# A change to a kernel

A Trainium2 kernel in Tile. Each change is traced through the code before it is run; then its result is given, and at the end why.

## The inputs

From the reference program:

~~~python
D_MODEL = 2048
BATCH = 1
SEQ = 256
DEPTH = 1
N_Q_HEADS = 32
N_KV_HEADS = 4
GROUP = N_Q_HEADS // N_KV_HEADS
HEAD_DIM = 64
ATTN_WIDTH = N_Q_HEADS * HEAD_DIM
KV_WIDTH = N_KV_HEADS * HEAD_DIM
WINDOW = 128
BLOCK = 128
NEG_INF = -1e30
N_BUCKETS = 32
MAX_DISTANCE = 128
LRU_WIDTH = D_MODEL
LRU_BLOCKS = 16
LRU_BLOCK_W = LRU_WIDTH // LRU_BLOCKS
CONV_WIDTH = 4
LRU_C = 8.0
D_FF = 4 * D_MODEL
EPS = 1e-6
IN_SPLITS = (LRU_WIDTH, LRU_WIDTH, ATTN_WIDTH, KV_WIDTH, KV_WIDTH, D_MODEL, D_MODEL)
IN_WIDTH = sum(IN_SPLITS)
kernel_name = "hybrid_rglru_swa_sink_sqrelu_adaln"
_drawn_inputs = setup_inputs
def setup_inputs(seed: int = 0) -> dict:
    key = jax.random.key(seed)
    ks = jax.random.split(key, 24)
    f32 = jnp.float32
    L, D = DEPTH, D_MODEL
    def nrm(k, shape, scale):
        return jax.random.normal(k, shape, f32) * scale
    a_c = jax.random.uniform(ks[12], (L, LRU_WIDTH), f32, 0.9, 0.999)
    a0 = a_c ** (1.0 / LRU_C)
    lam = jnp.log(a0) - jnp.log1p(-a0)
    return {
        "x": nrm(ks[0], (BATCH, SEQ, D), 1.0),
        "c": nrm(ks[1], (BATCH, D), 1.0),
        "w_ada": nrm(ks[2], (L, D, 6 * D), 0.5 * D ** -0.5),
        "b_ada": nrm(ks[3], (L, 6 * D), 0.02),
        "norm1_g": 1.0 + nrm(ks[4], (L, D), 0.02),
        "w_in": nrm(ks[5], (L, D, IN_WIDTH), D ** -0.5),
        "conv_w": nrm(ks[6], (L, CONV_WIDTH, LRU_WIDTH), CONV_WIDTH ** -0.5),
        "conv_b": nrm(ks[7], (L, LRU_WIDTH), 0.02),
        "lru_wa": nrm(ks[8], (L, LRU_BLOCKS, LRU_BLOCK_W, LRU_BLOCK_W), LRU_BLOCK_W ** -0.5),
        "lru_ba": nrm(ks[9], (L, LRU_WIDTH), 0.02),
        "lru_wx": nrm(ks[10], (L, LRU_BLOCKS, LRU_BLOCK_W, LRU_BLOCK_W), LRU_BLOCK_W ** -0.5),
        "lru_bx": nrm(ks[11], (L, LRU_WIDTH), 0.02),
        "lru_lambda": lam,
        "w_lru_out": nrm(ks[13], (L, LRU_WIDTH, D), LRU_WIDTH ** -0.5),
        "w_attn_out": nrm(ks[14], (L, ATTN_WIDTH, D), ATTN_WIDTH ** -0.5),
        "attn_sinks": nrm(ks[15], (L, N_Q_HEADS), 1.0),
        "rel_bias": nrm(ks[16], (N_BUCKETS, N_Q_HEADS), 0.5),
        "w_out": nrm(ks[17], (L, D, D), D ** -0.5),
        "norm2_g": 1.0 + nrm(ks[18], (L, D), 0.02),
        "w_ff1": nrm(ks[19], (L, D, D_FF), D ** -0.5),
        "w_ff2": nrm(ks[20], (L, D_FF, D), D_FF ** -0.5),
        "final_g": 1.0 + nrm(ks[21], (D,), 0.02),
    }
def setup_inputs(seed=0):
    import zlib
    import numpy as np
    out = dict(_drawn_inputs(seed))
    spreads = {}
    factors = {'norm1_g': 8.0,
     'conv_b': 5.788,
     'lru_wa': 2.769,
     'lru_ba': 44.347,
     'lru_bx': 8.0,
     'attn_sinks': 44.551,
     'rel_bias': 3.551,
     'norm2_g': 16.76,
     'final_g': 7.754}
    for name, (base, spread) in spreads.items():
        noise = np.random.default_rng([zlib.crc32(name.encode()), seed]).standard_normal(out[name].shape)
        drawn = base * np.exp(spread * noise) if base else spread * noise
        out[name] = __import__('jax').numpy.asarray(drawn.astype(out[name].dtype))
    for name, factor in factors.items():
        out[name] = (out[name] * factor).astype(out[name].dtype)
    return out
~~~

## The kernel

This version passes the check below.

~~~python
import math
from contextlib import ExitStack
import numpy as np
import concourse.bass as bass
import concourse.tile as tile
from concourse import mybir
from concourse._compat import with_exitstack
F32 = mybir.dt.float32
F32R = mybir.dt.float32r
AF = mybir.ActivationFunctionType
ALU = mybir.AluOpType
PSUM = bass.MemoryType.PSUM
DRAM = bass.MemoryType.DRAM
P = 128
T = 256
KT = 16
NH = 32
HD = 64
NEG = -1e30
EPS = 1e-6
F_K, F_V, F_Q, F_LX, F_LG, F_GA, F_GB = 0, 2, 4, 20, 36, 52, 68
W_IN_ORDER = (list(range(48, 50)) + list(range(50, 52)) + list(range(32, 48)) + list(range(0, 16))
              + list(range(16, 32)) + list(range(52, 68)) + list(range(68, 84)))
RAW_BUFS, WH_BUFS, WCH = 4, 3, 1024
LAG, CC, CG, CV, CS = 2, 1, .6, .3, 2.5
SSD = 4
LAG, CC, CG, CV, CS = 2, 1.0, 0.6, 0.3, 2.5
ADA_LAST, QUIET_OUT, QUIET_FF1 = 0.3, 2, 3
LOOK, CREDIT, Z_FROM, ADA_RATE, ADA_FIRST = 2, 2.3, 12, 0.45, 0.85
PASSES = [(0, 2, 56), (2, 6, 56), (6, 10, 40)]
NATIVE = {(2, u) for u in range(0, 56, 16)}
NATIVE_REST = set()
ADA_ORDER = ([j + KT * s for j in range(KT) for s in (0, 1)] + [KT * s + j for s in (2, 4, 3, 5) for j in range(KT)])
def _done(f):
    return max([k1 for k0, k1, n in PASSES if f < n], default=0)
V_BADA, V_G1, V_CW, V_CB, V_BA, V_BX, V_LAM, V_G2, V_GF, V_C, V_SINK = (
    0, 96, 112, 176, 192, 208, 224, 240, 256, 272, 288)
NV = 288 + 2 * NH
@with_exitstack
def hybrid_layer(ctx: ExitStack, tc: tile.TileContext, x, xt, wada, w_p, w_r, w_f, vec, lruw, relb,
                 onehot, maskc, ident, out):
    nc = tc.nc
    te, ve, se = nc.tensor, nc.vector, nc.scalar
    cp = ctx.enter_context(tc.tile_pool(name="cp", bufs=1))
    wp = ctx.enter_context(tc.tile_pool(name="wp", bufs=2))
    kp = ctx.enter_context(tc.tile_pool(name="kp", bufs=49))
    tp = ctx.enter_context(tc.tile_pool(name="tp", bufs=9))
    sp = ctx.enter_context(tc.tile_pool(name="sp", bufs=2))
    pg = ctx.enter_context(tc.tile_pool(name="pg", bufs=4, space=PSUM))
    pa = ctx.enter_context(tc.tile_pool(name="pa", bufs=4, space=PSUM))
    dp = ctx.enter_context(tc.tile_pool(name="dp", bufs=1, space=DRAM))
    cnt = [0]
    def nm(s):
        cnt[0] += 1
        return f"{s}{cnt[0]}"
    def pair(dt=F32):
        return kp.tile([P, 2, T], dt, tag="k2", name=nm("k"))
    def tmp(shape=(P, 2, T), dt=F32):
        return tp.tile(list(shape), dt, tag="t2", name=nm("t"))
    def bank(shape):
        return pa.tile(list(shape), F32, tag="pa", name=nm("pa"))
    vc = cp.tile([P, NV], F32, name="vc")
    nc.sync.dma_start(out=vc, in_=vec)
    idt = cp.tile([P, P], F32, name="idt")
    nc.sync.dma_start(out=idt, in_=ident)
    xtok = {}
    for b in range(2):
        for q in range(4):
            xtok[b, q] = kp.tile([P, 512], F32, tag="k2", name=nm("xt"))
            nc.sync.dma_start(out=xtok[b, q], in_=xt[b, :, q * 512:(q + 1) * 512])
    ones = cp.tile([P, P], F32, name="ones")
    ve.memset(ones, 1.0)
    eps = cp.tile([P, 1], F32, name="eps")
    ve.memset(eps, EPS)
    def rstd_cols(ss):
        st = sp.tile([P, 8], F32, tag="st", name=nm("st"), bufs=2)
        v, s, r, q = st[:, 0:2], st[:, 2:4], st[:, 4:6], st[:, 6:8]
        ve.tensor_scalar(out=v, in0=ss, scalar1=1.0 / 2048, scalar2=EPS, op0=ALU.mult, op1=ALU.add)
        se.activation(s, v, AF.Sqrt)
        ve.reciprocal(out=r, in_=s)
        ve.scalar_tensor_tensor(out=q, in0=r, scalar=-0.5, in1=r, op0=ALU.mult, op1=ALU.mult)
        ve.tensor_tensor(out=q, in0=q, in1=v, op=ALU.mult)
        ve.scalar_tensor_tensor(out=r, in0=q, scalar=1.5, in1=r, op0=ALU.add, op1=ALU.mult)
        return r
    def rstd_of(accsq):
        ps = bank([P, 2])
        for b in range(2):
            te.matmul(ps[:, b:b + 1], lhsT=accsq[:, b * P:(b + 1) * P], rhs=ones[:, 0:1], start=True, stop=True)
        r = rstd_cols(ps)
        dg = tmp([P, T])
        for b in range(2):
            ve.tensor_scalar(out=dg[:, b * P:(b + 1) * P], in0=idt, scalar1=r[:, b:b + 1], scalar2=None,
                             op0=ALU.mult)
        pr = bank([P, T])
        te.matmul(pr, lhsT=ones, rhs=dg, start=True, stop=True)
        rs = sp.tile([P, T], F32, tag="rs", name=nm("rs"), bufs=1)
        se.activation(rs, pr, AF.Copy)
        return rs
    def sumsq(asq, xt, first):
        if first:
            se.activation(asq, xt, AF.Square)
        else:
            q = tmp([P, T])
            se.activation(q, xt, AF.Square)
            ve.tensor_tensor(out=asq, in0=asq, in1=q, op=ALU.add)
    def split(src, bias=None):
        hl = pair(F32R)
        if bias is None:
            se.activation(hl[:, 0], src, AF.Copy)
            ve.tensor_tensor(out=hl[:, 1], in0=src, in1=hl[:, 0].bitcast(F32), op=ALU.subtract)
        else:
            se.activation(hl[:, 0], src, AF.Identity, bias=bias)
            ve.scalar_tensor_tensor(out=hl[:, 1], in0=src, scalar=bias, in1=hl[:, 0].bitcast(F32),
                                    op0=ALU.add, op1=ALU.subtract)
        return hl
    def w_dma(src, n):
        raw = wp.tile([P, 2048], F32, tag="raw", name=nm("rw"), bufs=RAW_BUFS)
        nc.sync.dma_start(out=raw[:, :n], in_=src)
        return raw, n
    def w_split(raw, n):
        parts = []
        for o in range(0, n, WCH):
            c = min(WCH, n - o)
            wh = wp.tile([P, WCH], F32R, tag="wh", name=nm("wh"), bufs=WH_BUFS)
            se.activation(wh[:, :c], raw[:, o:o + c], AF.Copy)
            wl = wp.tile([P, WCH], F32R, tag="wl", name=nm("wl"), bufs=WH_BUFS)
            ve.tensor_tensor(out=wl[:, :c], in0=raw[:, o:o + c], in1=wh[:, :c].bitcast(F32), op=ALU.subtract)
            parts.append((wh, wl))
        return parts
    def w_load(src, n):
        return w_split(*w_dma(src, n))
    def gemm(parts, o, acts):
        ps = pg.tile([P, T], F32, tag="pg", name=nm("pg"))
        n = len(acts)
        for k, hl in enumerate(acts):
            e = (o + k) * P
            wh, wl = parts[e // WCH]
            w = slice(e % WCH, e % WCH + P)
            te.matmul(ps, lhsT=wh[:, w], rhs=hl[:, 0], start=k == 0, stop=False)
            te.matmul(ps, lhsT=wh[:, w], rhs=hl[:, 1], start=False, stop=False)
            te.matmul(ps, lhsT=wl[:, w], rhs=hl[:, 0], start=False, stop=k == n - 1)
        return ps
    def gemm_native(raw, o, k0, k1):
        ps = pg.tile([P, T], F32, tag="pg", name=nm("pg"))
        for k in range(k0, k1):
            e = (o + k - k0) * P
            te.matmul(ps, lhsT=raw[:, e:e + P], rhs=xs[k // 2][:, k % 2], start=k == k0, stop=k == k1 - 1)
        return ps
    full = [0]
    sc = cp.tile([P, KT], F32, name="sc")
    tc.keep_in_program_order(se.activation(sc, vc[:, V_C:V_C + KT], AF.Sigmoid))
    ve.tensor_tensor(out=sc, in0=sc, in1=vc[:, V_C:V_C + KT], op=ALU.mult)
    tc.keep_in_program_order(se.activation(tmp([P, 1]), ones[:, 0:1], AF.Sqrt))
    scr = cp.tile([P, KT * P], F32, name="scr")
    for q in range(4):
        pc = bank([P, 512])
        dg = tmp([P, 512])
        ve.tensor_tensor(out=dg.rearrange("p (k f) -> p k f", k=4), in0=idt[:, None, :].broadcast_to((P, 4, P)),
                         in1=sc[:, 4 * q:4 * q + 4, None].broadcast_to((P, 4, P)), op=ALU.mult)
        te.matmul(pc, lhsT=ones, rhs=dg, start=True, stop=True)
        se.activation(scr[:, q * 512:(q + 1) * 512], pc, AF.Copy)
    ssq = sp.tile([P, 2, 4], F32, tag="ssq", name="ssq", bufs=1)
    ss1 = sp.tile([P, 2], F32, tag="ss1", name="ss1", bufs=1)
    for b in range(2):
        for q in range(4):
            xq = xtok[b, q]
            if b == 0:
                ve.tensor_tensor_reduce(out=tmp([P, 512]), in0=xq, in1=xq, scale=1.0, scalar=0.0, op0=ALU.mult,
                                        op1=ALU.add, accum_out=ssq[:, b, q:q + 1])
            else:
                se.activation(tmp([P, 512]), xq, AF.Square, accum_out=ssq[:, b, q:q + 1])
    ve.tensor_reduce(out=ss1, in_=ssq, axis=mybir.AxisListType.X, op=ALU.add)
    rs1 = rstd_cols(ss1)
    xs = []
    for q in range(4):
        for b in range(2):
            ve.tensor_scalar(out=xtok[b, q], in0=xtok[b, q], scalar1=rs1[:, b:b + 1], scalar2=None, op0=ALU.mult)
        for j in (2 * q, 2 * q + 1):
            px = bank([P, 512])
            for i in range(2):
                for b in range(2):
                    e = (2 * (j % 2) + i) * P
                    te.transpose(px[:, i * T + b * P:i * T + (b + 1) * P], xtok[b, q][:, e:e + P], idt)
            xs.append(pair())
            se.activation(xs[j].rearrange("p a b -> p (a b)"), px, AF.Copy)
    mod = cp.tile([P, 6 * KT], F32, name="mod")
    ada_next = [0]
    def ada_unit():
        n = ada_next[0]
        ada_next[0] += 1
        raw = wp.tile([P, KT * P], F32, tag="raw", name=nm("ra"), bufs=RAW_BUFS)
        nc.sync.dma_start(out=raw, in_=wada[n])
        c = ADA_ORDER[n]
        r = ve.tensor_tensor_reduce(out=raw, in0=raw, in1=scr, scale=1.0, scalar=vc[:, V_BADA + c:V_BADA + c + 1],
                                    op0=ALU.mult, op1=ALU.add, accum_out=mod[:, c:c + 1])
        if n in (0, 4):
            tc.keep_in_program_order(r)
        return n
    h = [None] * KT
    a1 = cp.tile([P, KT], F32, name="a1")
    def ada_norm1():
        n = ada_unit()
        if n % 2 == 1:
            j = n // 2
            xj = xs[j // 2][:, j % 2]
            ve.scalar_tensor_tensor(out=a1[:, j:j + 1], in0=mod[:, KT + j:KT + j + 1], scalar=1.0,
                                    in1=vc[:, V_G1 + j:V_G1 + j + 1], op0=ALU.add, op1=ALU.mult)
            se.activation(xj, xj, AF.Identity, scale=a1[:, j:j + 1], bias=mod[:, j:j + 1])
            h[j] = split(xj)
    for _ in range(2 * PASSES[0][1] - 2):
        ada_norm1()
    relt = cp.tile([32, NH], F32, name="relt")
    ud = dp.tile([32, 384], F32, name="ud")
    def rel_lines():
        ohc, mkc, ub = (tmp([32, 384]) for _ in range(3))
        for t, src in ((relt, relb), (ohc, onehot), (mkc, maskc)):
            tc.keep_in_program_order(se.dma_start(out=t, in_=src))
        pu = bank([32, 384])
        te.matmul(pu, lhsT=relt, rhs=ohc, start=True, stop=True)
        ve.tensor_tensor(out=ub, in0=pu, in1=mkc, op=ALU.add)
        se.dma_start(out=ud, in_=ub)
    sp4 = cp.tile([P, KT], F32, name="sp4")
    sp8 = cp.tile([P, KT], F32, name="sp8")
    def softplus():
        lam = vc[:, V_LAM:V_LAM + KT]
        t = tmp([P, 6, KT])
        e, s, d, s2, pl, z = (t[:, i] for i in range(6))
        tc.keep_in_program_order(se.activation(e, lam, AF.Abs))
        se.activation(e, e, AF.Exp, scale=-1.0)
        ve.tensor_scalar(out=d, in0=e, scalar1=2.0, scalar2=None, op0=ALU.add)
        ve.reciprocal(out=d, in_=d)
        ve.tensor_tensor(out=s, in0=e, in1=d, op=ALU.mult)
        ve.tensor_tensor(out=s2, in0=s, in1=s, op=ALU.mult)
        ve.tensor_scalar(out=pl, in0=s2, scalar1=1.0 / 15, scalar2=1.0 / 13, op0=ALU.mult, op1=ALU.add)
        for n in (11, 9, 7, 5, 3, 1):
            ve.tensor_tensor(out=pl, in0=pl, in1=s2, op=ALU.mult)
            ve.tensor_scalar(out=pl, in0=pl, scalar1=1.0 / n, scalar2=None, op0=ALU.add)
        ve.tensor_tensor(out=pl, in0=pl, in1=s, op=ALU.mult)
        ve.tensor_scalar(out=z, in0=lam, scalar1=-4.0, scalar2=0.0, op0=ALU.mult, op1=ALU.max)
        ve.scalar_tensor_tensor(out=sp4, in0=pl, scalar=8.0, in1=z, op0=ALU.mult, op1=ALU.add)
        ve.tensor_scalar(out=sp8, in0=sp4, scalar1=-2.0, scalar2=None, op0=ALU.mult)
    res = {}
    cur = [None]
    def add_part(ps, f):
        sc_q = F_Q <= f < F_LX
        if f not in res:
            if f % 2 == 0:
                cur[0] = pair()
            res[f] = cur[0][:, f % 2]
            se.activation(res[f], ps, AF.Copy, scale=0.125 if sc_q else 1.0)
        elif sc_q:
            ve.scalar_tensor_tensor(out=res[f], in0=ps, scalar=0.125, in1=res[f], op0=ALU.mult, op1=ALU.add)
        else:
            ve.tensor_tensor(out=res[f], in0=ps, in1=res[f], op=ALU.add)
    n_pass, ada_due = 0, 0.0
    for k0, k1, n in PASSES:
        kw = k1 - k0
        per = KT // kw
        for u in range(0, n, per):
            nf = min(per, n - u)
            raw = w_dma(w_p[n_pass, :, 0:nf * kw * P], nf * kw * P)
            n_pass += 1
            while h[k1 - 1] is None:
                ada_norm1()
            if (k0, u) in NATIVE:
                for i in range(nf):
                    add_part(gemm_native(raw[0], i * kw, k0, k1), u + i)
            else:
                wts = w_split(*raw)
                for i in range(nf):
                    add_part(gemm(wts, i * kw, h[k0:k1]), u + i)
            ada_due += ADA_FIRST
            while ada_due > 0 and ada_next[0] < 2 * KT:
                ada_norm1()
                ada_due -= 1
    rel_lines()
    softplus()
    while ada_next[0] < 2 * KT:
        ada_norm1()
    units, side = [], []
    w_off = [0]
    def add_unit(run, src=None, n=2048, native=False):
        if src is None:
            src = w_f[full[0]]
            full[0] += 1
        units.append((run, src, n, native))
    def later(cost, fn, *a):
        side.append((cost, fn, a))
    def in_unit(f, fin, nf=1):
        kd = _done(f)
        if kd:
            n = (KT - kd) * nf * P
            src = w_r[w_off[0]:w_off[0] + n * P].rearrange("(p n) -> p n", p=P)
            w_off[0] += n * P
            def run(w):
                for i in range(nf):
                    o = i * (KT - kd)
                    ps = gemm_native(w, o, kd, KT) if f in NATIVE_REST else gemm(w, o, h[kd:])
                    fin(f + i, ps, res[f + i])
            add_unit(run, src, n, f in NATIVE_REST)
        else:
            add_unit(lambda w: fin(f, gemm(w, 0, h), None))
    def in_units(f0, n, fin):
        f = f0
        while f < f0 + n:
            nf = 2 if f + 1 < f0 + n and _done(f) == _done(f + 1) and _done(f) >= KT // 2 else 1
            in_unit(f, lambda f, ps, part: fin(f - f0, ps, part), nf)
            f += nf
    kd = [cp.tile([P, T], F32, name=f"kd{i}") for i in range(4)]
    vtok = cp.tile([P, 2, T], F32, name="vtok")
    def k_fin(f, ps, part):
        for hf in range(2):
            src = slice(64 * hf, 64 * hf + 64)
            for o in range(2):
                ve.tensor_tensor(out=kd[2 * f + hf][64 * o:64 * o + 64, ::-1], in0=ps[src], in1=part[src],
                                 op=ALU.add)
    def v_fin(f, ps, part):
        vr = tmp([P, T])
        ve.tensor_tensor(out=vr[:, ::-1], in0=ps, in1=part, op=ALU.add)
        pt = bank([P, T])
        for b in range(2):
            te.transpose(pt[:, b * P:(b + 1) * P], vr[:, b * P:(b + 1) * P], idt)
        for b in range(2):
            se.activation(vtok[:, b, f * P:(f + 1) * P], pt[:, b * P:(b + 1) * P], AF.Copy)
    tab = {"name": None, "cur": [], "prev": []}
    def table(name, ins):
        if name != tab["name"]:
            tab["name"], tab["prev"], tab["cur"] = name, tab["cur"], []
        for p in tab["prev"]:
            tc.add_manual_dep(ins.ins, p.name,
                              mybir.DependencyInfo(mybir.DependencyClass.NoSync, mybir.DependencyReason.DATA),
                              reason="activation table")
        tab["cur"].append(ins.ins)
    HALVES = ((0, slice(0, 128)), (1, slice(128, 384)))
    ast = {}
    def att_scores(g):
        kv = g // 2
        bt = sp.tile([P, 4, T], F32, tag="bias", name=nm("bt"), bufs=1)
        se.dma_start(out=bt, in_=bass.AP(tensor=ud.tensor, offset=ud.offset + 4 * g * 384,
                                         ap=[[1, P], [384, 4], [1, T]]))
        st = sp.tile([P, 4, 8], F32, tag="ast", name=nm("as"), bufs=2)
        m, ng, dn, es = st[:, 0], st[:, 1], st[:, 2], st[:, 3]
        ss = []
        sink = vc[:, V_SINK + 8 * g:V_SINK + 8 * g + 8]
        for t in range(2):
            q = res[F_Q + 2 * g + t]
            pss = [bank([P, 384]) for _ in range(2)]
            for qs, ks, sl in ((slice(0, 128), slice(128, 256), slice(0, 128)),
                               (slice(128, 256), slice(0, 256), slice(128, 384))):
                for i in range(2):
                    hd = slice(64 * i, 64 * i + 64)
                    te.matmul(pss[i][:, sl], lhsT=q[hd, qs], rhs=kd[kv][hd, ks], start=True, stop=True)
            for i in range(2):
                s = tmp([P, 384])
                for b, sl in HALVES:
                    c = 2 * (2 * t + i) + b
                    ve.tensor_tensor_reduce(out=s[:, sl], in0=pss[i][:, sl], in1=bt[:, 2 * t + i, 0:128 * (b + 1)],
                                            scale=1.0, scalar=sink[:, c:c + 1], op0=ALU.add, op1=ALU.max,
                                            accum_out=m[:, c:c + 1])
                ss.append(s)
        ve.tensor_scalar(out=ng, in0=m, scalar1=-1.0, scalar2=None, op0=ALU.mult)
        ve.tensor_tensor(out=es, in0=sink, in1=m, op=ALU.subtract)
        table("exp", se.activation(es, es, AF.Exp))
        for i in range(4):
            for b, sl in HALVES:
                c = 2 * i + b
                table("exp", se.activation(ss[i][:, sl], ss[i][:, sl], AF.Exp, bias=ng[:, c:c + 1],
                                           accum_out=dn[:, c:c + 1]))
        ve.tensor_tensor(out=dn, in0=dn, in1=es, op=ALU.add)
        ve.reciprocal(out=dn, in_=dn)
        ast[g] = ss, dn
    def att_values(g):
        kv = g // 2
        ss, dn = ast.pop(g)
        vs = slice(64 * kv, 64 * kv + 64)
        for t in range(2):
            po = bank([P, T])
            pvs = []
            for i in (2 * t, 2 * t + 1):
                for b, sl in HALVES:
                    c = 2 * i + b
                    ve.tensor_scalar(out=ss[i][:, sl], in0=ss[i][:, sl], scalar1=dn[:, c:c + 1], scalar2=None,
                                     op0=ALU.mult)
                pt = bank([P, 384])
                for n, j in enumerate((0, 2, 1)):
                    te.transpose(pt[:, n * P:(n + 1) * P], ss[i][:, j * P:(j + 1) * P], idt)
                pv = tmp([P, 384])
                se.activation(pv, pt, AF.Copy)
                pvs.append(pv)
            for kb, cols, pc in ((1, slice(0, 256), slice(0, 256)), (0, slice(128, 256), slice(256, 384))):
                for i in range(2):
                    te.matmul(po[64 * i:64 * i + 64, cols], lhsT=vtok[:, kb, vs], rhs=pvs[i][:, pc],
                              start=kb == 1, stop=kb == 0)
            se.activation(res[F_Q + 2 * g + t], po, AF.Copy)
    def q_fin(f, ps, part):
        ve.scalar_tensor_tensor(out=part, in0=ps, scalar=0.125, in1=part, op0=ALU.mult, op1=ALU.add)
        if f % 2 == 1:
            later(CS, att_scores, f // 2)
            if f > 1:
                later(CV, att_values, f // 2 - 1)
            if f == 15:
                later(CV, att_values, 7)
    lw, ri, ys, cv = {}, {}, {}, {}
    def lru_conv(j):
        if j % 4 == 0:
            lw[0] = sp.tile([P, 4, 2, P], F32, tag="lruw", name=nm("lw"), bufs=1)
            tc.keep_in_program_order(nc.sync.dma_start(out=lw[0], in_=lruw[j // 4]))
        if j % 2 == 0:
            ys[0] = tmp()
        xj, y = res[F_LX + j], ys[0][:, j % 2]
        def cw(k):
            c = V_CW + k * KT + j
            return vc[:, c:c + 1]
        se.activation(y, xj, AF.Identity, scale=cw(3), bias=vc[:, V_CB + j:V_CB + j + 1])
        for d in (3, 2, 1):
            ve.scalar_tensor_tensor(out=y[:, d:], in0=xj[:, :T - d], scalar=cw(3 - d), in1=y[:, d:],
                                    op0=ALU.mult, op1=ALU.add)
        cv[j] = y
    def lru_gates(j):
        xj, y = res[F_LX + j], cv.pop(j)
        pr, pi = bank([P, T]), bank([P, T])
        te.matmul(pr, lhsT=lw[0][:, j % 4, 0], rhs=y, start=True, stop=True)
        te.matmul(pi, lhsT=lw[0][:, j % 4, 1], rhs=y, start=True, stop=True)
        t = ri[j] = tmp()
        r, i = t[:, 0], t[:, 1]
        table("sigmoid", se.activation(r, pr, AF.Sigmoid, bias=vc[:, V_BA + j:V_BA + j + 1]))
        table("sigmoid", se.activation(i, pi, AF.Sigmoid, bias=vc[:, V_BX + j:V_BX + j + 1]))
        ve.tensor_tensor(out=xj, in0=i, in1=y, op=ALU.mult)
    def lru_decay(j):
        r, a = ri[j][:, 0], ri[j][:, 1]
        table("exp", se.activation(a, r, AF.Exp, scale=sp8[:, j:j + 1]))
        table("exp", se.activation(r, r, AF.Tanh, scale=sp4[:, j:j + 1]))
        ve.scalar_tensor_tensor(out=r, in0=a, scalar=1.0, in1=r, op0=ALU.add, op1=ALU.mult)
        se.activation(a, r, AF.Identity, scale=-1.0, bias=ones[:, 0:1])
        ve.scalar_tensor_tensor(out=r, in0=r, scalar=2.0, in1=r, op0=ALU.subtract, op1=ALU.mult)
    def lru_scan(j):
        t = ri.pop(j)
        u = res[F_LX + j]
        table("sqrt", se.activation(t[:, 0], t[:, 0], AF.Sqrt, scale=-1.0))
        ve.tensor_tensor(out=u[:, 1:T], in0=u[:, 1:T], in1=t[:, 0, 1:T], op=ALU.mult)
        ve.tensor_tensor_scan(out=u, data0=t[:, 1], data1=u, initial=0.0, op0=ALU.mult, op1=ALU.add)
    def lx_fin(j, ps, part):
        ve.tensor_tensor(out=part, in0=ps, in1=part, op=ALU.add)
        if j % 4 == 3:
            for i in range(j - 3, j + 1 + LAG):
                if i <= j:
                    later(CC, lru_conv, i)
                if i - LAG >= j - 3:
                    later(CG, lru_gates, i - LAG)
            for i in range(j - 3, j + 1):
                later(0.8, lru_decay, i)
            for i in range(j - 3, j + 1):
                later(1.0, lru_scan, i)
    rec = {}
    c_gelu = math.sqrt(2.0 / math.pi)
    def lru_gelu(j):
        gt = res[F_LG + j]
        t = tmp()
        s, w = t[:, 0], t[:, 1]
        se.activation(s, gt, AF.Square, scale=math.sqrt(0.044715))
        ve.scalar_tensor_tensor(out=s, in0=s, scalar=1.0, in1=gt, op0=ALU.add, op1=ALU.mult)
        table("exp", se.activation(w, s, AF.Tanh, scale=c_gelu))
        ve.scalar_tensor_tensor(out=w, in0=w, scalar=1.0, in1=gt, op0=ALU.add, op1=ALU.mult)
        ve.scalar_tensor_tensor(out=res[F_LX + j], in0=w, scalar=0.5, in1=res[F_LX + j], op0=ALU.mult, op1=ALU.mult)
    def lg_fin(j, ps, part):
        ve.tensor_tensor(out=part, in0=ps, in1=part, op=ALU.add)
        later(1.6, lru_gelu, j)
    bg = [None]
    def branch_gate(f, ps, part):
        if part is None:
            if f % 2 == 0:
                bg[0] = pair()
            res[f] = bg[0][:, f % 2]
            se.activation(res[f], ps, AF.Tanh, scale=0.5)
        else:
            ve.tensor_tensor(out=part, in0=ps, in1=part, op=ALU.add)
            se.activation(part, part, AF.Tanh, scale=0.5)
    att, mg = {}, {}
    def split_att(f):
        att[f] = split(res[F_Q + f])
    def ya_unit(f):
        def run(w):
            if f == 0:
                for j in range(16):
                    rec[j] = split(res[F_LX + j])
            ps = gemm(w, 0, [rec[j] for j in range(16)])
            later(0.4, split_att, f)
            ta = res[F_GA + f]
            ve.scalar_tensor_tensor(out=ta, in0=ta, scalar=1.0, in1=ps, op0=ALU.add, op1=ALU.mult)
        add_unit(run)
    def yb_unit(f):
        def run(w):
            ps = gemm(w, 0, [att[j] for j in range(16)])
            ta, tb = res[F_GA + f], res[F_GB + f]
            ve.scalar_tensor_tensor(out=tb, in0=tb, scalar=1.0, in1=ps, op0=ALU.add, op1=ALU.mult)
            ve.tensor_tensor(out=ta, in0=ta, in1=tb, op=ALU.add)
            mg[f] = split(ta)
        add_unit(run)
    x1, x1p, z = {}, {}, {}
    g1h = cp.tile([P, KT], F32, name="g1h")
    a2 = cp.tile([P, KT], F32, name="a2")
    stat = {}
    def make_z(f):
        t = z[f] = kp.tile([P, 516], F32R, tag="k2", name=nm("z"))
        sh = mod[:, 3 * KT + f:3 * KT + f + 1]
        al = a2[:, f:f + 1]
        se.activation(t[:, 0:256], x1[f], AF.Copy, scale=al)
        ve.scalar_tensor_tensor(out=t[:, 258:514], in0=x1[f], scalar=al, in1=t[:, 0:256].bitcast(F32),
                                op0=ALU.mult, op1=ALU.subtract)
        ve.tensor_copy(t[:, 256:257], sh)
        ve.tensor_tensor(out=t[:, 257:258], in0=sh, in1=t[:, 256:257].bitcast(F32), op=ALU.subtract)
    def out_unit(f):
        def run(w):
            ps = gemm(w, 0, [mg[j] for j in range(16)])
            if f == 0:
                ve.tensor_scalar(out=g1h, in0=mod[:, 2 * KT:3 * KT], scalar1=0.5, scalar2=None, op0=ALU.mult)
                stat[2] = sp.tile([P, T], F32, tag="asq", name=nm("asq"), bufs=1)
            if f % 2 == 0:
                x1p[f // 2] = pair()
                nc.sync.dma_start(out=x1p[f // 2], in_=x[f // 2])
            o = x1[f] = x1p[f // 2][:, f % 2]
            ve.scalar_tensor_tensor(out=o, in0=ps, scalar=g1h[:, f:f + 1], in1=o, op0=ALU.mult, op1=ALU.add)
            sumsq(stat[2], o, f == 0)
            if f == Z_FROM:
                flush(5 * KT)
                ve.scalar_tensor_tensor(out=a2, in0=mod[:, 4 * KT:5 * KT], scalar=1.0, in1=vc[:, V_G2:V_G2 + KT],
                                        op0=ALU.add, op1=ALU.mult)
                for i in range(f):
                    later(0.5, make_z, i)
            if f >= Z_FROM:
                later(0.5, make_z, f)
            if f == 15:
                flush()
                stat[2] = rstd_of(stat[2])
        add_unit(run)
    ff = {}
    def ff1_unit(c, f):
        def run(w):
            ps = pg.tile([P, 258], F32, tag="pg", name=nm("pg"))
            for k in range(KT):
                wh, wl = w[k * P // WCH]
                e = slice(k * P % WCH, k * P % WCH + P)
                te.matmul(ps, lhsT=wh[:, e], rhs=z[k][:, 0:258], start=k == 0, stop=False)
                te.matmul(ps[:, 0:256], lhsT=wh[:, e], rhs=z[k][:, 258:514], start=False, stop=False)
                te.matmul(ps, lhsT=wl[:, e], rhs=z[k][:, 0:258], start=False, stop=k == KT - 1)
            sh = sp.tile([P, 1], F32, tag="sh", name=nm("sh"), bufs=3)
            ve.tensor_reduce(out=sh, in_=ps[:, 256:258], axis=mybir.AxisListType.X, op=ALU.add)
            t = tmp()
            ve.tensor_tensor(out=t[:, 0], in0=ps[:, 0:256], in1=stat[2], op=ALU.mult)
            se.activation(t[:, 0], t[:, 0], AF.Relu, bias=sh)
            se.activation(t[:, 1], t[:, 0], AF.Square)
            ff[c, f] = split(t[:, 1])
        add_unit(run)
    def ff2_unit(c, f):
        def run(w):
            if c == 0:
                flush(5 * KT + f + 1)
            ps = gemm(w, 0, [ff[c, j] for j in range(16)])
            ve.scalar_tensor_tensor(out=x1[f], in0=ps, scalar=mod[:, 5 * KT + f:5 * KT + f + 1], in1=x1[f],
                                    op0=ALU.mult, op1=ALU.add)
            if c == 3:
                if f == 0:
                    stat[3] = sp.tile([P, T], F32, tag="asq", name=nm("asq"), bufs=1)
                if f < 15:
                    sumsq(stat[3], x1[f], f == 0)
                else:
                    stat[4] = tmp([P, T])
                    se.activation(stat[4], x1[f], AF.Square)
                se.activation(x1[f], x1[f], AF.Copy, scale=vc[:, V_GF + f:V_GF + f + 1])
        add_unit(run)
    def flush(n_ada=0):
        while side:
            _, fn, a = side.pop(0)
            fn(*a)
        while ada_next[0] < n_ada:
            ada_unit()
    in_units(F_K, 2, k_fin)
    in_units(F_V, 2, v_fin)
    in_units(F_Q, 16, q_fin)
    in_units(F_LX, 16, lx_fin)
    in_units(F_LG, 16, lg_fin)
    in_units(F_GA, 16, lambda f, ps, part: branch_gate(F_GA + f, ps, part))
    in_units(F_GB, 16, lambda f, ps, part: branch_gate(F_GB + f, ps, part))
    n_ya = len(units)
    n_z = n_ya + 32 + Z_FROM
    n_ff1 = n_ya + 48
    for f in range(16):
        ya_unit(f)
    for f in range(16):
        yb_unit(f)
    for f in range(16):
        out_unit(f)
    for c in range(4):
        for f in range(16):
            ff1_unit(c, f)
        for f in range(16):
            ff2_unit(c, f)
    ready, credit, ada_credit = {}, 0.0, 0.0
    for n, (run, src, size, native) in enumerate(units):
        for j in range(n, min(n + LOOK + 1, len(units))):
            if j not in ready:
                ready[j] = w_dma(*units[j][1:3])[0] if units[j][3] else w_load(*units[j][1:3])
        if n == n_ya:
            flush()
        run(ready[n])
        ready[n] = None
        credit = min(credit + CREDIT * size / 2048, 6.0)
        while credit > 0 and side:
            cost, fn, a = side.pop(0)
            fn(*a)
            credit -= cost
        left = n_z - n
        if n < n_ya:
            ada_credit += size / 2048 * ADA_RATE
        else:
            ada_credit += max(0, 5 * KT - ada_next[0]) / left if left > 0 else ADA_LAST
        if n_ff1 - QUIET_OUT <= n < n_ff1 or n_ff1 + 16 - QUIET_FF1 <= n < n_ff1 + 16:
            continue
        while ada_credit > 0 and ada_next[0] < 6 * KT:
            ada_unit()
            ada_credit -= 1
    def turn(n):
        q, b = divmod(n, 2)
        pt = bank([P, 512]) if n % 2 else pg.tile([P, 512], F32, tag="pg", name=nm("pt"))
        for i in range(4):
            te.transpose(pt[:, i * P:(i + 1) * P], x1[4 * q + i][:, b * P:(b + 1) * P], idt)
        return pt
    turned = [turn(n) for n in range(2)]
    pq = bank([P, 2])
    for b in range(2):
        for n in (3, 4):
            te.matmul(pq[:, b:b + 1], lhsT=stat[n][:, b * P:(b + 1) * P], rhs=ones[:, 0:1], start=n == 3, stop=n == 4)
    rs3 = rstd_cols(pq)
    for n in range(8):
        q, b = divmod(n, 2)
        pt = turned[n] if n < 2 else turn(n)
        o = tmp([P, 512])
        ca = 256 if n == 0 else 512 if n % 2 else 0
        if ca > 0:
            se.activation(o[:, :ca], pt[:, :ca], AF.Copy, scale=rs3[:, b:b + 1])
        if ca < 512:
            ve.tensor_scalar(out=o[:, ca:], in0=pt[:, ca:], scalar1=rs3[:, b:b + 1], scalar2=None, op0=ALU.mult)
        nc.sync.dma_start(out=out[b, :, q * 512:(q + 1) * 512], in_=o)
def _buckets():
    rel = np.arange(128)
    big = 16 + (np.log(np.maximum(rel, 1).astype(np.float32) / np.float32(16)) / np.float32(math.log(8.0))
                * np.float32(16)).astype(np.int32)
    return np.where(rel < 16, rel, np.minimum(big, 31))
def _cols(v):
    return np.asarray(v).reshape(-1, P).T
def _tiles(w):
    k, f = w.shape
    return w.reshape(k // P, P, f // P, P).transpose(2, 1, 0, 3)
def _pack(i):
    a = {k: np.asarray(v) for k, v in i.items()}
    f32 = np.float32
    d = {}
    xt = a["x"][0].T.reshape(8, 2, P, T).transpose(0, 2, 1, 3)
    d["x"] = xt.reshape(8, P, 2, T)
    d["xt"] = a["x"][0].reshape(2, P, KT * P)
    d["wada"] = a["w_ada"][0].T.reshape(6 * KT, P, KT * P)[np.array(ADA_ORDER)]
    wi = _tiles(a["w_in"][0])[np.array(W_IN_ORDER)]
    units = []
    for k0, k1, n in PASSES:
        per = KT // (k1 - k0)
        for u in range(0, n, per):
            w = np.zeros((P, KT * P), f32)
            t = wi[u:min(u + per, n), :, k0:k1].transpose(1, 0, 2, 3).reshape(P, -1)
            w[:, :t.shape[1]] = t
            units.append(w)
    d["w_p"] = np.stack(units)
    na = max(n for _, _, n in PASSES)
    rest, f = [], 0
    for f0, n in ((F_K, 2), (F_V, 2), (F_Q, 16), (F_LX, 16), (F_LG, 16), (F_GA, 16)):
        f = f0
        while f < f0 + n and _done(f):
            nf = 2 if f + 1 < f0 + n and _done(f) == _done(f + 1) and _done(f) >= KT // 2 else 1
            rest.append(wi[f:f + nf, :, _done(f):].transpose(1, 0, 2, 3).reshape(-1))
            f += nf
    d["w_r"] = np.concatenate(rest)
    t1 = _tiles(a["w_ff1"][0])
    t2 = _tiles(a["w_ff2"][0])
    fl = [wi[na:], _tiles(a["w_lru_out"][0]), _tiles(a["w_attn_out"][0]), _tiles(a["w_out"][0])]
    for c in range(4):
        fl += [t1[16 * c:16 * c + 16], t2[:, :, 16 * c:16 * c + 16]]
    d["w_f"] = np.concatenate(fl).reshape(-1, P, 2048)
    vec = np.zeros((P, NV), f32)
    for o, v in ((V_BADA, a["b_ada"]), (V_G1, a["norm1_g"]), (V_CW, a["conv_w"]), (V_CB, a["conv_b"]),
                 (V_BA, a["lru_ba"]), (V_BX, a["lru_bx"]), (V_LAM, a["lru_lambda"]), (V_G2, a["norm2_g"]),
                 (V_GF, a["final_g"]), (V_C, a["c"])):
        cv = _cols(v)
        vec[:, o:o + cv.shape[1]] = cv
    vec[:, V_SINK:] = np.repeat(a["attn_sinks"].reshape(-1), 2)[None, :]
    d["vec"] = vec
    lw = np.stack([a["lru_wa"][0], a["lru_wx"][0]], axis=1)
    d["lruw"] = lw.reshape(4, 4, 2, P, P).transpose(0, 3, 1, 2, 4)
    d["relb"] = a["rel_bias"]
    oh = np.zeros((32, 384), f32)
    mk = np.full((32, 384), NEG, f32)
    b = _buckets()
    for m in range(127, 255):
        oh[b[m - 127], m] = 1.0
        mk[:, m] = 0.0
    d["onehot"], d["maskc"], d["ident"] = oh, mk, np.eye(P, dtype=f32)
    return {k: np.ascontiguousarray(v) for k, v in d.items()}
OUT_SHAPE = (2, P, KT * P)
def kernel(**inputs):
    import concourse.bacc as bacc
    from concourse.bass_utils import run_bass_kernel_spmd
    nc = bacc.Bacc("TRN2", target_bir_lowering=False, num_devices=1)
    arrays, args = {}, []
    for name, v in _pack(inputs).items():
        arrays[f"in_{name}_dram"] = v
        args.append(nc.dram_tensor(f"in_{name}_dram", v.shape, mybir.dt.from_np(v.dtype), kind="ExternalInput").ap())
    args.append(nc.dram_tensor("out_0_dram", OUT_SHAPE, F32, kind="ExternalOutput").ap())
    with tile.TileContext(nc) as tc:
        hybrid_layer(tc, *args)
    r = run_bass_kernel_spmd(nc, [arrays], core_ids=[0])
    o = np.asarray(r.results[0]["out_0_dram"])
    return o.reshape(1, T, KT * P)
~~~

## The check

Each version is built for the chip and then run in the instruction-level simulator with its race detector on. The run must end, and the outputs must be finite and agree with the reference within bounds. A version can fail by a data race, a semaphore race, a deadlock, NaN or inf, wrong values, a read of memory that it has not written, or a refusal by the build. The simulator fills memory that was never written with NaN and refuses most reads of bytes that still belong to an earlier tile. Tile gives a tile its slot at its first write; tiles of one tag take their slots in the order in which the code first writes them, while other ready work may be reordered; a deadlock over slots is found when the kernel is built. The race detector takes semaphore waits and drains, with what follows from them, as order. Queue order serves between TensorE's matmuls and transposes, except in the row-tile case below; on another engine it does not order a compute instruction's write after an earlier compute instruction's read, whatever the distance. It also counts as data races, when nothing orders them, two engines on one PSUM bank and 32-partition quadrant, reads included; two matmuls from different row tiles of one tiling mode into one bank and quadrant; and two Pool instructions in which different Q7 cores both read or both write the same 16 partitions, the cores being counted from each operand's start partition. A wait on an engine's compute instruction covers its earlier compute instructions. Most reads of SBUF or PSUM bytes last written under another tensor's name are refused, padding included.

## Change 1, to the kernel above

~~~diff
--- before.py
+++ after.py
@@ -551,22 +551,62 @@
             se.activation(t[:, 1], t[:, 0], AF.Square)
             ff[c, f] = split(t[:, 1])
         add_unit(run)
-    def ff2_unit(c, f):
+    xk, acc, g2b, gfb, cur2 = {}, {}, {}, {}, {}
+    ssf = sp.tile([P, 2, 4], F32, tag="ssf", name="ssf", bufs=1)
+    def turn_x1(q):
+        for b in range(2):
+            pt = bank([P, 512])
+            for i in range(4):
+                te.transpose(pt[:, i * P:(i + 1) * P], x1[4 * q + i][:, b * P:(b + 1) * P], idt)
+            xk[b, q] = kp.tile([P, 512], F32, tag="k2", name=nm("xk"))
+            se.activation(xk[b, q], pt, AF.Copy)
+    def gate2_line(q):
+        g2b[q] = line_of(mod[:, 5 * KT + 4 * q:5 * KT + 4 * q + 4])
+        gfb[q] = line_of(vc[:, V_GF + 4 * q:V_GF + 4 * q + 4])
+    def line_of(cols):
+        pc = bank([P, 512])
+        dg = tmp([P, 512])
+        ve.tensor_tensor(out=dg.rearrange("p (k f) -> p k f", k=4), in0=idt[:, None, :].broadcast_to((P, 4, P)),
+                         in1=cols[:, :, None].broadcast_to((P, 4, P)), op=ALU.mult)
+        te.matmul(pc, lhsT=ones, rhs=dg, start=True, stop=True)
+        o = kp.tile([P, 512], F32, tag="k2", name=nm("ln"))
+        se.activation(o, pc, AF.Copy)
+        return o
+    def ff2_unit(c, q, u):
         def run(w):
+            if c == 3 and u == 0:
+                if q == 0:
+                    flush(6 * KT)
+                later(1.0, gate2_line, q)
+            if u == 0:
+                for b in range(2):
+                    cur2[b] = pg.tile([P, 512], F32, tag="pg", name=nm("pg"))
+            for k in range(4):
+                wh, wl = w[k // 2]
+                e = slice(k % 2 * 512, k % 2 * 512 + 512)
+                hl = ff[c, 4 * u + k]
+                first, last = u == 0 and k == 0, u == 3 and k == 3
+                for b in range(2):
+                    t = slice(b * P, b * P + P)
+                    te.matmul(cur2[b], lhsT=hl[:, 0, t], rhs=wh[:, e], start=first, stop=False)
+                    te.matmul(cur2[b], lhsT=hl[:, 0, t], rhs=wl[:, e], start=False, stop=False)
+                    te.matmul(cur2[b], lhsT=hl[:, 1, t], rhs=wh[:, e], start=False, stop=last)
+            if u < 3:
+                return
+            for b in range(2):
+                if c == 0:
+                    acc[b, q] = kp.tile([P, 512], F32, tag="k2", name=nm("ac"))
+                    se.activation(acc[b, q], cur2[b], AF.Copy)
+                else:
+                    ve.tensor_tensor(out=acc[b, q], in0=cur2[b], in1=acc[b, q], op=ALU.add)
+                if c == 3:
+                    o, x_ = acc[b, q], xk[b, q]
+                    ve.tensor_tensor(out=o, in0=o, in1=g2b[q], op=ALU.mult)
+                    ve.tensor_tensor(out=o, in0=o, in1=x_, op=ALU.add)
+                    se.activation(x_, o, AF.Square, accum_out=ssf[:, b, q:q + 1])
+                    ve.tensor_tensor(out=o, in0=o, in1=gfb[q], op=ALU.mult)
             if c == 0:
-                flush(5 * KT + f + 1)
-            ps = gemm(w, 0, [ff[c, j] for j in range(16)])
-            ve.scalar_tensor_tensor(out=x1[f], in0=ps, scalar=mod[:, 5 * KT + f:5 * KT + f + 1], in1=x1[f],
-                                    op0=ALU.mult, op1=ALU.add)
-            if c == 3:
-                if f == 0:
-                    stat[3] = sp.tile([P, T], F32, tag="asq", name=nm("asq"), bufs=1)
-                if f < 15:
-                    sumsq(stat[3], x1[f], f == 0)
-                else:
-                    stat[4] = tmp([P, T])
-                    se.activation(stat[4], x1[f], AF.Square)
-                se.activation(x1[f], x1[f], AF.Copy, scale=vc[:, V_GF + f:V_GF + f + 1])
+                later(1.0, turn_x1, q)
         add_unit(run)
     def flush(n_ada=0):
         while side:
@@ -593,8 +633,9 @@
     for c in range(4):
         for f in range(16):
             ff1_unit(c, f)
-        for f in range(16):
-            ff2_unit(c, f)
+        for q in range(4):
+            for u in range(4):
+                ff2_unit(c, q, u)
     ready, credit, ada_credit = {}, 0.0, 0.0
     for n, (run, src, size, native) in enumerate(units):
         for j in range(n, min(n + LOOK + 1, len(units))):
@@ -619,27 +660,16 @@
         while ada_credit > 0 and ada_next[0] < 6 * KT:
             ada_unit()
             ada_credit -= 1
-    def turn(n):
-        q, b = divmod(n, 2)
-        pt = bank([P, 512]) if n % 2 else pg.tile([P, 512], F32, tag="pg", name=nm("pt"))
-        for i in range(4):
-            te.transpose(pt[:, i * P:(i + 1) * P], x1[4 * q + i][:, b * P:(b + 1) * P], idt)
-        return pt
-    turned = [turn(n) for n in range(2)]
-    pq = bank([P, 2])
-    for b in range(2):
-        for n in (3, 4):
-            te.matmul(pq[:, b:b + 1], lhsT=stat[n][:, b * P:(b + 1) * P], rhs=ones[:, 0:1], start=n == 3, stop=n == 4)
-    rs3 = rstd_cols(pq)
+    ss3 = sp.tile([P, 2], F32, tag="ss1", name="ss3", bufs=1)
+    ve.tensor_reduce(out=ss3, in_=ssf, axis=mybir.AxisListType.X, op=ALU.add)
+    rs3 = rstd_cols(ss3)
     for n in range(8):
         q, b = divmod(n, 2)
-        pt = turned[n] if n < 2 else turn(n)
-        o = tmp([P, 512])
-        ca = 256 if n == 0 else 512 if n % 2 else 0
-        if ca > 0:
-            se.activation(o[:, :ca], pt[:, :ca], AF.Copy, scale=rs3[:, b:b + 1])
-        if ca < 512:
-            ve.tensor_scalar(out=o[:, ca:], in0=pt[:, ca:], scalar1=rs3[:, b:b + 1], scalar2=None, op0=ALU.mult)
+        o = acc[b, q]
+        if n % 2:
+            se.activation(o, o, AF.Copy, scale=rs3[:, b:b + 1])
+        else:
+            ve.tensor_scalar(out=o, in0=o, scalar1=rs3[:, b:b + 1], scalar2=None, op0=ALU.mult)
         nc.sync.dma_start(out=out[b, :, q * 512:(q + 1) * 512], in_=o)
 def _buckets():
     rel = np.arange(128)
@@ -679,10 +709,10 @@
             f += nf
     d["w_r"] = np.concatenate(rest)
     t1 = _tiles(a["w_ff1"][0])
-    t2 = _tiles(a["w_ff2"][0])
+    t2 = a["w_ff2"][0].reshape(4, 4, 4, P, 4, 512).transpose(0, 4, 1, 3, 2, 5).reshape(4, 16, P, KT, P)
     fl = [wi[na:], _tiles(a["w_lru_out"][0]), _tiles(a["w_attn_out"][0]), _tiles(a["w_out"][0])]
     for c in range(4):
-        fl += [t1[16 * c:16 * c + 16], t2[:, :, 16 * c:16 * c + 16]]
+        fl += [t1[16 * c:16 * c + 16], t2[c]]
     d["w_f"] = np.concatenate(fl).reshape(-1, P, 2048)
     vec = np.zeros((P, NV), f32)
     for o, v in ((V_BADA, a["b_ada"]), (V_G1, a["norm1_g"]), (V_CW, a["conv_w"]), (V_CB, a["conv_b"]),
~~~

### Trace

1. Hunks in order.
 - `ff2_unit(c, q, u)` replaces `ff2_unit(c, f)`. It holds `cur2[0..1]`, two [128,512] fp32 tiles of tag "pg", over four units. It adds `acc`, `xk`, `g2b` and `gfb` in tag "k2", `ssf` in `sp`, and `turn_x1`, `gate2_line` and `line_of`, which use `bank` and `tmp`.
 - The unit loop becomes q in 0..3, u in 0..3.
 - The tail drops `turn`, `pq`, `stat[3]` and `stat[4]`. It adds `ss3` in tag "ss1" and scales `acc` in place before the output DMA.
 - `_pack` lays out `w_ff2` anew as `t2` of shape (4,16,P,KT,P).

2. Weight layout. `reshape(4, 4, 4, P, 4, 512)` reads row = ((c*4+u)*4+k)*128+p and column = q*512+j. The transpose (0,4,1,3,2,5) gives (c,q,u,p,k,j), so slice `t2[c]` holds unit 4q+u with 4*512 = 2048 values per partition. The loop issues q outer and u inner, the same order. First trip: unit 0 holds rows 0..511, columns 0..511. Middle trip: c=2, q=1, u=2 holds rows (32+8+k)*128+p, columns 512..1023. Last trip: c=3, unit 15 holds rows up to 8191, columns 1536..2047. The count stays at 16 units per chunk, so `full[0]` stays aligned.

3. Operand indices. `w_split` gives two parts of 1024 columns. `w[k // 2]` with `e = k % 2 * 512` picks k=0 at part 0 0:512, k=1 at 512:1024, and k=3 at part 1 512:1024. The activation `ff[c, 4 * u + k]` holds feature tile 16c+4u+k, because ff1 unit f uses `t1[16c+f]`. That agrees with step 2. The stationary `hl[:, 0, t]` is [128,128] F32R and the moving `wh[:, e]` is [128,512] F32R. The output of 512 fp32 is one bank, within the limit of one matmul. The product is [token, feature], and the terms hi*hi, hi*lo and lo*hi are those of `gemm`.

4. Does holding an accumulation group open over four units lose bits? `first` is true only for u=0, k=0, and only on the first of three matmuls; `last` comes at u=3, k=3. The Trainium skill's PSUM page says that a `first_mm` clears the `has_written` bits of its whole bank on the quadrants it writes, so two open groups that both start in one bank and quadrant would clash. `cur2[0]` and `cur2[1]` are separate one-bank tiles, and `turn_x1` and `line_of` write "pa" banks. No foreign start can reach the bank, so the group stays intact.

5. Slots of "pg": 4. One q holds 2, and the next q's two first writes take the other 2 or wait for copies traced earlier. The next ff1 `ps` takes a slot after those. No wait points forward.

6. Slots of "k2": 49. Could the new tiles exceed them? At the end of ff1 in c=0: z 16, ff 16, x1p 8 = 40. After q=0, acc adds 2 for 42, and `turn_x1(0)` adds 2 for 44, then x1p[0..1] release, giving 42. After q=1: 44. In q=2, acc gives 46, the turn peaks at 48, and it ends at 46. In q=3 acc gives 48 even if `ff[0]` were still held, but its last readers are the matmuls before the acc copy. So 16 slots come free before `xk` of q=3 is written. In ff1 of c=1..3: z 16, acc 8, xk 8, ff 16 = 48. For ff1 of c=2 one slot is spare at first, and then it waits on matmuls of ff2 c=1, which are already traced. In ff2 of c=3 z is dead: 16+8+8+8 lines = 40. The tightest counts are 48 of 49, and no deadlock over slots follows.

7. Is `turn_x1` run in time, and before x1 dies or changes? It is queued at u=3 of c=0. Credit grows by 2.3 per unit against cost 1.0, so it pops in the same unit's loop. `x1` is final after `out_unit`, since no ff2 unit writes it any more. `make_z` for all f had run by the end of `flush()` at f==15. The transposes place x1[4q+i] at columns i*128.., so xk is [token, q*512+feature]. Both readers of each x1p pair come before its release.

8. Are `g2b` and `gfb` there at u=3 of c=3? `later(1.0, gate2_line, q)` goes in at u=0, after the flush at q==0, and pops after that unit. Python therefore finds the keys at u=3. `flush(6 * KT)` forces every `ada_unit`, so `mod[:, 80:96]` is written. `ADA_ORDER` ends with s=5, and the earlier uses of mod already had their own flush to 80. The raw tiles inside that flush follow the look-ahead raws, whose readers do not depend on them.

9. `line_of`: dg[p, k, f] = idt[p,f]*cols[p,k]. The ones matmul gives cols[f,k] at column k*128+f on all partitions, so feature (4q+k)*128+f is right for both `mod` and `V_GF`. The slice `cols[:, :, None]` has the same form as the one used on `sc`, taken on an AP slice; views are indexed again elsewhere, as `y[:, d:]`.

10. Epilogue. For c=0 `se.activation(acc...)` writes all 512 columns; for c=1,2,3 VectorE adds, with only one PSUM input. At c=3 o = acc*g2 + xk, then Square writes over `xk`, whose last reader was the add. This crosses VectorE to ScalarE on a true dependency, so Tile puts a semaphore there. The later multiply by `gfb` writes o after Square reads it: a write after a read across engines, also tracked on tile accesses. `accum_out` fills `ssf[:, b, q]` for all 8 (b,q) before `tensor_reduce` reads [P,2,4]. Squares are taken before `gfb`, as the norm needs.

11. Tail. `ss3` reuses the "ss1" slot after `ss1` was read at the start. `rstd_cols(ss3)` gives per-token columns, and token sits on the partition, so `rs3[:, b:b+1]` fits. The in-place scale and the DMA to `out[b, :, q*512...]` match OUT_SHAPE. The removed `stat[3]` and `stat[4]` have no reader left, and `stat[2]` still serves ff1.

12. Space. k2: 49*2080 = 101,920; t2: 18,432; wp: 57,344; cp about 17,700; sp about 10,700 with `ssf` 32. The sum is about 206,100 against about 212,800, more than 5 KiB free. The growth is 32 bytes.

13. Weights pressure: "wh" and "wl" keep 3 slots with two tiles per unit. Part 0 is released after k=1 and part 1 after k=3, in the same order as first writes, so look-ahead waits only on earlier units.

14. Weighing. No fault was reached. The riskiest new access is the `xk`/`acc` allocation in "k2", closed by the count of at most 48 live, with the ff tiles read out before `acc`. Next is the PSUM group held over four units, closed by one bank per `cur2` tile. The forecast is a pass, with remaining doubt on the builder's handling of tight slots.

Verdict before the run: it passes the check (chance of passing: 85 in 100).

### Result

The version passed the check.

## Why change 1 passed

A near version deadlocked:

~~~text
DeadlockException: Deadlock detected!
Tile k2129_14403 (needed by I-14404, InstActivation from kernel.py::109) is waiting for a slot of tag 'k2' of pool 'kp' (bufs=49); all of that tag's slots are held by ac1684_11514, ac1685_11516, ac1714_11676, ac1715_11678, ac1743_11835, ac1744_11837, ac1772_11994, ac1773_11996, k2048_13791, k2057_13859, k2066_13927, k2075_13995, k2084_14063, k2093_14131, k2102_14199, k2111_14267, k2120_14335, ln1952_13262, ln1955_13268, ln1980_13414, ln1983_13420, ln2008_13566, ln2011_13572, ln2036_13718, ln2039_13724, xk1687_11523, xk1689_11530, xk1717_11685, xk1719_11692, xk1746_11844, xk1748_11851, xk1775_1 [cut]
[cut]
~~~

From that version to this one:

~~~diff
--- before.py
+++ after.py
@@ -575,4 +575,8 @@
     def ff2_unit(c, q, u):
         def run(w):
+            if c == 3 and u == 0:
+                if q == 0:
+                    flush(6 * KT)
+                later(1.0, gate2_line, q)
             if u == 0:
                 for b in range(2):
@@ -604,8 +608,4 @@
             if c == 0:
                 later(1.0, turn_x1, q)
-            if c == 1 and q == 0:
-                flush(6 * KT)
-            if c == 1:
-                later(1.0, gate2_line, q)
         add_unit(run)
     def flush(n_ada=0):
~~~

The tightest place is tag "k2" with `bufs=49`. In a later ff1 chunk, 16 `z` tiles, 8 `acc` and 8 `xk` are live: 32 slots. The chunk's 16 `ff` tiles bring that to 48. `z` must live until the last ff1 unit of c=3, because `ff1_unit` reads every `z[k]`. So there is no room for the 8 tiles of `line_of`, `g2b` and `gfb`, during ff1.

The line that protects this is `if c == 3 and u == 0:` around `later(1.0, gate2_line, q)`. Every ff1 unit is traced by then and `z` can be released, so the live set is 16 `ff`, 8 `acc`, 8 `xk` and at most 8 lines: 40.

The near version made the lines under `if c == 1:`. In ff1 of c=2 the set is then 16+8+8+8 = 40, which leaves 9 slots for 16 `ff` tiles. The message lists 8 `ac`, 9 `k` (k2048 to k2120) and 8 `ln` tiles, then `xk` tiles until it is cut. The tenth, `k2129`, waits. The cut part likely holds the last `xk` and the 16 `z`. No `ff` slot can come free before ff2, which needs all 16. The slot rule is stated by the check; the numbers come from the code and message.

On a chip. No chip run of this version is shown, and a pass in the simulator leaves that open.

The trace in hindsight. The forecast was right. Step 6 decided it: it counted ff1 of c=1..3 as "z 16, acc 8, xk 8, ff 16 = 48" and ff2 of c=3 as 40 with the lines, both confirmed on recount. Step 8 adds that `gate2_line` goes in at u=0 and its keys exist at u=3. One clause of step 8 is too broad: `g1h` reads `mod[:, 2 * KT:3 * KT]` in `out_unit(0)`, before the flush to 80 at `Z_FROM`, and `ada_norm1` uses `mod` without a flush. The change leaves both untouched, so the verdict does not rest on it. The space sum of step 12 recounts to 206,144 bytes against about 212,800. The result settles the doubt of step 14 about tight slots, and the weight layout of step 2 within the check's bounds. The trace did not spell out that making the lines before the last ff1 chunk would overfill the tag; the near run shows it.

To carry over. When a change adds long-lived tiles to a shared tag, count the live tiles in every phase that follows their first write, and check that they are first written only after the tiles they must replace have had their last reader.
